# A change to a kernel

A Trainium2 kernel in raw Bass. Each change is traced through the code before it is run; then its result is given, and at the end why.

## The inputs

From the reference program:

~~~python
D_MODEL = 1024
BATCH = 1
SEQ = 512
DEPTH = 1
HEAD_DIM = 64
NSA_HEADS = 8
NSA_KV_HEADS = 2
NSA_REP = NSA_HEADS // NSA_KV_HEADS
CMP_LEN = 32
CMP_STRIDE = 16
CMP_HIDDEN = 256
SLC_LEN = 64
SLC_COUNT = 16
WINDOW = 512
DSA_HEADS = 8
KV_LATENT = 128
IDX_HEADS = 8
IDX_DIM = 64
IDX_TOPK_MAX = 256
N_HEADS_TOTAL = NSA_HEADS + DSA_HEADS
MIX_WIDTH = N_HEADS_TOTAL * HEAD_DIM
N_BUCKETS = 32
BUCKET_EXACT = 16
BUCKET_MAX_DIST = 128
N_EXPERTS = 32
TOP_K = 4
D_EXPERT = D_MODEL
SWIGLU_LIMIT = 7.0
SWIGLU_ALPHA = 1.702
MOE_BLOCK = 128
Q_BLOCK = 128
SLC_Q_BLOCK = 32
FORCE_SCORE = 1e4
LN_EPS = 1e-5
RMS_EPS = 1e-6
DEEPNORM_ALPHA = (2 * DEPTH) ** 0.25
DEEPNORM_BETA = (8 * DEPTH) ** -0.25
IN_COLS = sum(IN_SPLITS)
kernel_name = 'hybrid_nsa_dsa_moe_deepnorm_block'
~~~

The reference program's inputs, by name, type and shape:

~~~text
x: float32 [1, 512, 1024]
c: float32 [1, 1024]
w_ada: float32 [1, 1024, 6144]
b_ada: float32 [1, 6144]
w_in: float32 [1, 1024, 2528]
cmp_k_pos: float32 [1, 32, 64]
cmp_k_w1: float32 [1, 2048, 256]
cmp_k_w2: float32 [1, 256, 64]
cmp_v_pos: float32 [1, 32, 64]
cmp_v_w1: float32 [1, 2048, 256]
cmp_v_w2: float32 [1, 256, 64]
ckv_gain: float32 [1, 128]
kidx_gain: float32 [1, 64]
kidx_bias: float32 [1, 64]
w_uk: float32 [1, 8, 128, 64]
w_uv: float32 [1, 8, 128, 64]
nsa_out_gain: float32 [1, 512]
dsa_out_gain: float32 [1, 512]
rel_bias: float32 [32, 16]
w_out: float32 [1, 1024, 1024]
ln1_gain: float32 [1, 1024]
ln1_bias: float32 [1, 1024]
w_router: float32 [1, 1024, 32]
b_router: float32 [1, 32]
w_gate: float32 [1, 32, 1024, 1024]
b_gate: float32 [1, 32, 1024]
w_up: float32 [1, 32, 1024, 1024]
b_up: float32 [1, 32, 1024]
w_down: float32 [1, 32, 1024, 1024]
b_down: float32 [1, 32, 1024]
ln2_gain: float32 [1, 1024]
ln2_bias: float32 [1, 1024]
~~~

## The kernel

This version passes the check below. Parts that the changes do not touch are left out, as marked.

~~~python
import math
from contextlib import ExitStack
import concourse.bass as bass
import numpy as np
from concourse import mybir
T = 512
D = 1024
P = 128
QT = T // P
KC = D // P
DH = 64
NH = 8
NG = 2
# ... lines 14 to 18 left out
NE = 32
TOPK_EXP = 4
# ... lines 21 to 42 left out
NOWHERE = 4096
C_ID, C_TRI, C_IOTA, C_CMASK, C_CAUS, C_TV, C_W = 0, 128, 256, 384, 512, 640, 644
M_J, M_IOTA, M_TIE, M_THR, M_K, M_PAR, M_E, M_W = 0, 1, 33, 66, 82, 210, 338, 339
FIRST_A, FIRST_B = 0, 1
def build_layer(nc, a, out):
    f32, bf16, i32, u32 = mybir.dt.float32, mybir.dt.bfloat16, mybir.dt.int32, mybir.dt.uint32
    ALU, ACT, AX = mybir.AluOpType, mybir.ActivationFunctionType, mybir.AxisListType
    ds = bass.ds
    ctx = ExitStack()
    with ctx:
        def sb(name, shape, dt=f32):
            return ctx.enter_context(nc.sbuf_tensor(name, shape, dt))
        def sem(name):
            return ctx.enter_context(nc.semaphore(name))
# ... lines 57 to 61 left out
        ringf = ring[:, :, :].rearrange("p a b -> p (a b)")
        hTf = hT[:, :, :].rearrange("p a b -> p (a b)")
        w_in = ringf[:, 0:KC * IN_COLS].rearrange("p (k n) -> p k n", k=KC)
        ada1 = att[:, :].rearrange("p (k n) -> p k n", k=KC)
        def part(first, *shape):
# ... lines 67 to 69 left out
            v = att[:, first:first + n]
# ... lines 71 to 89 left out
        X = pa[:, 2048:4096].rearrange("p (s g t) -> p s g t", s=2, g=NG)
        PT = ringf[:, 16384:19456].rearrange("p (u h n) -> p u h n", u=3, h=2)
# ... lines 92 to 101 left out
        cst = sb("cst", [P, C_W])
        ident = cst[:, C_ID:C_ID + P]
# ... lines 104 to 106 left out
        cbias = sb("cbias", [P, NKK, NH])
# ... lines 108 to 127 left out
        w2 = ringf[:, 20224:20480].rearrange("p (s f d) -> p s f d", s=2, f=2)
        wukv = ringf[:, 20480:21504].rearrange("p (s h d) -> p s h d", s=2, h=NH)
        sel_s = ringf[:, 21504:23040].rearrange("p (q t) -> p q t", q=3)
        E_sb = ringf[0:16, 21504:21504 + EW]
        selm = ringf[:, 23040:23808].bitcast(bf16).rearrange("p (q t) -> p q t", q=3)
        ada_bias = ringf[:, 20480:21504].rearrange("p (u n) -> p u n", u=4)
        rst, msq, rtmp = small[:, 580:584], small[:, 584:588], small[:, 588:592]
        ones = ringf[:, 24096:24224]
        cone = ringf[:, 24320:24576].bitcast(bf16)
        banks = ctx.enter_context(nc.psum_tensor("banks", [P, 8, 512], f32))
        bank = [banks[:, n, :] for n in range(8)]
# ... lines 139 to 141 left out
        w_out = ringf[:, 8192:16384].rearrange("p (k n) -> p k n", k=KC)
        ada_ring = [ringf[:, n * 4096:(n + 1) * 4096].rearrange("p (k n) -> p k n", k=KC) for n in range(4)]
# ... lines 144 to 148 left out
        yt = ringf[:, 16384:18432].rearrange("p (u n) -> p u n", u=2)
        h2 = ringf[:, 18432:20480].rearrange("p (u n) -> p u n", u=2)
        h2T = ringf[:, 20480:21504].rearrange("p (k t) -> p k t", k=KC)
        ada_part = ringf[:, 22016:22784].rearrange("p (u n) -> p u n", u=3)
        w_rt = ringf[:, 23808:24064].rearrange("p (k e) -> p k e", k=KC)
        b_rt = ringf[:, 24064:24096]
        ms = master[:, :, :].rearrange("p a b -> p (a b)")
        cb = cbias[:, :, :].rearrange("p a b -> p (a b)")
        TG = cb[:, 0:198].bitcast(bf16).rearrange("p (q e n) -> p q e n", q=QT, n=3)
        posr = cb[:, 200:332].rearrange("p (q n) -> p q n", q=QT)
        moe_cst = cb[:, 332:365]
        iota4 = moe_cst[:, M_IOTA:M_IOTA + GT].unsqueeze(1).to_broadcast([P, 4, GT])
        TGk = cb[:, 365:377].bitcast(bf16).rearrange("p (q n) -> p q n", q=QT)
        base_i, ends_i, done7_i = cb[:, 377:409].bitcast(i32), cb[:, 445:448].bitcast(i32), cb[:, 413:445].bitcast(i32)
        slot_tok, backv, warm = cb[:, 409:410], cb[:, 410:411], cb[:, 411:412]
        perm_i, done_i = identb[:, 0:64].bitcast(i32), identb[:, 64:128].bitcast(i32)
        land_i = ms[:, 0:NX + 2].bitcast(i32)
        G2 = cst[:, 256:512]
        item_i = cst[:, 512:512 + NXL].bitcast(i32)
        lnst = misc[:, 768:816].rearrange("p (q n) -> p q n", q=QT)
        lnmv = misc[:, 816:824].rearrange("p (q n) -> p q n", q=QT)
        lnr = misc[:, 824:832].rearrange("p (n q) -> p n q", q=QT)
        val = misc[:, 832:840].rearrange("p (n v) -> p n v", v=2)
# ... lines 172 to 177 stand in the diff
        tc = ringf[0:NE, 22272:22272 + M_W - M_TIE]
        tie, thr = tc[:, 0:33], tc[:, M_THR - M_TIE:M_THR - M_TIE + 16]
        kth, parity = tc[:, M_K - M_TIE:M_K - M_TIE + NX], tc[:, M_PAR - M_TIE:M_PAR - M_TIE + NX]
        ecol = tc[:, M_E - M_TIE:M_E - M_TIE + 1]
        steps = ringf[0:NE, 22592:23120].rearrange("p (e k) -> p e k", k=16)
        n33, key = ringf[0:NE, 23120:23153], ringf[0:NE, 23160:23193]
        tA, tB, tC = (ringf[0:NE, 23200 + 32 * n:23232 + 32 * n] for n in range(3))
        ccol = [ringf[0:NE, 23296 + n:23297 + n] for n in range(24)]
        WP = ringf[0:NE, 23328:23408].bitcast(bf16)
        diagG = ringf[0:NE, 23408:23424].bitcast(bf16)
        colsb = ringf[0:NE, 23424:23426].bitcast(bf16)
        Wf = ringf[0:NE, 23440:23568]
        trib = identb
        gcl = cst[:, 0:256]
        sig, ucl = (bank[n][:, 0:256] for n in (5, 6))
        yb, xg = (misc[:, 256 * n:256 * n + 256] for n in range(2))
        hTe = misc[:, 512:768].rearrange("p (k t) -> p k t", k=KC)
# ... lines 195 to 201 left out
        acc = ringf[:, 0:4096].rearrange("p (q n) -> p q n", q=QT)
        ft = ringf[:, 4096:8192].rearrange("p (q n) -> p q n", q=QT)
# ... lines 204 to 211 left out
        def loaded(name):
            if name not in loads:
                loads[name] = sem("ld_" + name)
            return loads[name]
# ... lines 216 to 251 left out
        s_O, s_oev, s_sq = sem("pair_done"), sem("pair_in_sbuf"), sem("squares_ready")
        s_ss, s_rt, s_mix = sem("squares_summed"), sem("inverse_roots_ready"), sem("mix_ready")
# ... lines 254 to 256 left out
        s_cS, s_cSub, s_cExp, s_cN = sem("cmp_logits"), sem("cmp_shifted"), sem("cmp_exp"), sem("cmp_probs")
        s_cT, s_cTev = sem("cmp_T"), sem("cmp_T_in_sbuf")
        s_hTa, s_gsig, s_tab, s_idb = sem("hT_ready_act"), sem("gates_ready"), sem("table_row_ready"), sem("square_bf16_ready")
        s_quart, s_qev = sem("ada_quarters_done"), sem("ada_quarters_in_sbuf")
# ... lines 261 to 267 stand in the diff
        s_free, s_open = sem("ring_part_free"), sem("expert_banks_open")
        s_wg = [sem(f"gate_up{k}_loaded") for k in range(KC)]
        s_wd = [sem(f"down{q}_loaded") for q in range(4)]
        s_bg, s_bd = sem("gate_up_bias_loaded"), sem("down_bias_loaded")
# ... lines 272 to 294 left out
        def half_of(h):
            return slice(h * DH, (h + 1) * DH)
# ... lines 297 to 308 left out
        def _(sp):
            def load(name, dst, src):
                sp.dma_start(dst, src).then_inc(loaded(name), 16)
            def row_load(n, src):
                dst = rows[n] if n < 5 else arena[:, 19 + n, :]
                load("rows", dst, src.to_broadcast([P, D]))
# ... lines 315 to 317 left out
            load("cst", cst[:, :], a["k_cst"])
# ... lines 319 to 330 left out
            with nc.allow_non_contiguous_dma(reason="small vectors with features on partitions"):
# ... lines 332 to 334 left out
                for half in range(2):
                    hs = slice(half * DH, (half + 1) * DH)
# ... lines 337 to 347 left out
            sp.wait_ge(loaded("tab"), 48)
# ... lines 349 to 363 left out
            for s, src in enumerate((kcT, vcT)):
                for g in range(NG):
                    for lp in range(2):
                        sp.dma_start(X[lp * DH:(lp + 1) * DH, s, g, 0:T - 1],
# ... lines 368 to 375 left out
            for n, c in enumerate((2, 4, 3, 5)):
                for j in range(4):
                    c0 = c * D + 256 * j
                    load("ada_bias", ada_bias[32 * j:32 * j + 32, n, :], a["b_ada"][:, c0:c0 + 256].to_broadcast([32, 256]))
            sp.wait_ge(s_sel, 3)
            load("w_rt", w_rt, a["w_router"][0].rearrange("(k p) n -> p k n", p=P))
            load("w_rt", b_rt, a["b_router"].to_broadcast([P, NE]))
# ... lines 383 to 391 left out
            def row_of(first, n):
                return first + n if type(first) is int else ds(first + n, 1)
            def gate_up_load(k, e, first, m):
                dst = arena[:, row_of(first, 2 * k + m), :]
                if type(first) is not int:
                    dst = dst.rearrange("p a n -> p (a n)")
                src = a["w_up" if m else "w_gate"][0, e].rearrange("a (p k) n -> k p (a n)", k=KC)[k]
                sp.dma_start(dst, src).then_inc(s_wg[k], 16)
            def down_load(q, e, first):
                rows2 = slice(first + 16 + 2 * q, first + 18 + 2 * q) if type(first) is int else ds(first + (16 + 2 * q), 2)
# ... lines 402 to 408 left out
            eA, eB = slice(FIRST_A, FIRST_A + 1), slice(FIRST_B, FIRST_B + 1)
            sp.wait_ge(s_quart, 4)
            for k in range(4):
                for m in range(2):
                    gate_up_load(k, eA, 0, m)
# ... lines 414 to 423 left out
            sp.wait_ge(loaded("ada_d"), 16)
# ... lines 425 to 434 left out
            sp.wait_ge(loaded("b_exp"), 48)
            def second(k):
                if k < 4:
                    sp.wait_ge(s_wg[k], 32)
                for m in range(2):
                    gate_up_load(k, eB, 24, m)
            for k in (2, 4, 5, 6, 7):
                second(k)
            def rows_out(q):
                sp.wait_ge(s_h2, q + 1)
                sp.dma_start(h2_rows[q * P:(q + 1) * P, :], h2[:, q % 2, :]).then_inc(s_h2st[q % 2], 16)
                sp.wait_ge(s_x1, q + 1)
# ... lines 447 to 469 stand in the diff
                sp.wait_ge(s_h2st[n], 32)
            sp.wait_ge(s_rT, QT)
            for q in (0, 1):
                down_load(q, eA, 0)
            sp.wait_ge(s_tables, 1)
            for q in (2, 3):
                down_load(q, eA, 0)
# ... lines 477 to 481 left out
            with sp.Fori(2, NE) as x:
# ... lines 483 to 486 left out
                first = b * 24
# ... lines 488 to 490 left out
                for k in range(KC):
                    if k == KC - 1:
# ... lines 493 to 495 left out
                    sp.wait_ge(s_wg[k], x * 32)
                    for m in range(2):
                        gate_up_load(k, e, first, m)
# ... lines 499 to 501 left out
                for q in range(4):
# ... lines 503 to 507 left out
                    down_load(q, e, first)
# ... lines 509 to 519 left out
        def _(pool):
            pool.wait_ge(loaded("cst"), 16)
            nc.gpsimd.memset(cone, 1.0)
            nc.gpsimd.memset(ones, 1.0)
            nc.gpsimd.tensor_copy(identb[:, :], ident).then_inc(s_idb, 1)
            pool.wait_ge(s_X, 16 * 8)
            pool.wait_ge(loaded("small"), 16 * 14)
            nc.gpsimd.memset(blk_pads, 0.0).then_inc(s_blk, 1)
            for s in range(2):
                for g in range(NG):
                    base = X[:, s, g, :]
                    for lh in range(2):
                        v = base[:, 16 * lh:16 * lh + 496].rearrange("p (c l m) -> p l c m", l=8, m=2)[:, :, :, 0]
                        nc.gpsimd.tensor_tensor(
                            blk[s][:, 2 * lh:2 * lh + 2, :, CP * g:CP * g + NCMP], v.rearrange("p (a b) c -> p a b c", b=4),
                            pos2[:, s, 8 * lh:8 * lh + 8].rearrange("p (a b) -> p a b", b=4).unsqueeze(3).to_broadcast([P, 2, 4, NCMP]),
                            ALU.add).then_inc(s_blk, 1)
            own = [0]
            def link(ins):
                own[0] += 1
                ins.then_inc(chain_s["pool"], 1)
                pool.wait_ge(chain_s["pool"], own[0])
            def squares(p):
                pool.wait_ge(s_oev, p + 1)
                n, first = p // 4, p % 4 == 0
                own_sq = sqs[n] if first else sq[:, 2 * n + 1, :]
                if first:
# ... lines 547 to 549 left out
                if p == NH - 1:
# ... lines 551 to 554 left out
            pool.wait_ge(s_cTev, 2)
            for p in range(NH - 1):
                squares(p)
            pool.wait_ge(s_S, 2 * NS)
            nc.gpsimd.tensor_copy(trib[:, :], cst[:, C_TRI:C_TRI + P]).then_inc(s_idb, 1)
# ... lines 560 to 565 stand in the diff
            nc.gpsimd.tensor_scalar(ln1g, ln1g, ALPHA, None, ALU.mult)
            nc.gpsimd.tensor_scalar(ln1b, ln1b, ALPHA, None, ALU.mult).then_inc(s_ab, 1)
            for q in range(QT):
                pool.wait_ge(s_xh, q + 1)
                pool.wait_ge(s_ab, 1)
# ... lines 571 to 614 left out
        def _(pe):
            pe.wait_ge(loaded("tab"), 32)
# ... lines 617 to 620 left out
            for n in range(17):
                last = nc.tensor.matmul(bank[7][:, n * NH:(n + 1) * NH], onehot[:, 384 + 16 * n:384 + 16 * n + P], tab[0:33, 0:NH],
                                        start=True, stop=True)
            last.then_inc(s_cb, 1)
            pe.wait_ge(loaded("x"), 16)
            pe.wait_ge(loaded("cst"), 16)
            def x_transposes(k):
                for q in range(QT):
                    last = nc.tensor.transpose(XB[k][:, q * P:(q + 1) * P],
                                               xn[:, q, k * P:(k + 1) * P], ident)
# ... lines 631 to 638 left out
            for k in range(KC):
                if k % 2 == 0:
                    pe.wait_ge(loaded(f"ada{k // 2}"), 16)
                for c in range(4):
                    last = nc.tensor.matmul(bank[7][32 * c:32 * c + 32, :], siluc[:, k:k + 1].to_broadcast([P, 32]),
                                            ada1[:, k, c * 512:(c + 1) * 512], start=(k == 0), stop=(k == KC - 1))
            last.then_inc(s_quart, 1)
            pe.wait_ge(s_qev, 1)
            for j in range(4):
                last = nc.tensor.transpose(bank[7][:, j * P:(j + 1) * P], ada_rows1[:, j * P:(j + 1) * P], ident)
# ... lines 649 to 659 left out
            def after_projection(i):
                if i == 6:
                    pe.wait_ge(s_nat, 1)
                    for q in range(QT):
                        nc.tensor.transpose(bank[4][:, q * P:(q + 1) * P], nat[:, q, N_CKV:N_CKV + P], ident)
                        last = nc.tensor.transpose(bank[5][:, q * P:(q + 1) * P], kin[:, q, :], ident)
# ... lines 666 to 680 left out
                if i == 14:
# ... lines 682 to 684 left out
                    pe.wait_ge(loaded("w1"), 64)
# ... lines 686 to 708 left out
                if i == 19:
                    pe.wait_ge(s_gTev, 1)
                    pe.wait_ge(s_kvev, 8)
                    pe.wait_ge(loaded("small"), 16 * 14)
# ... lines 713 to 722 left out
            for i, (tr, where, _dst) in enumerate(proj):
                if i in (0, 4, 8, 12, 16):
                    pe.wait_ge(loaded(f"w_in{i // 4}"), 16 * sum(w_in_part(m[1]) == i // 4 for m in W_IN_MOVES))
# ... lines 726 to 745 left out
            def quarters_part(i, m):
                if m == 0:
                    pe.wait_ge(loaded(f"ada{i}"), 48)
# ... lines 749 to 770 left out
            def roots_spread(n):
                pe.wait_ge(s_rt, n + 1)
                for q in range(QT):
                    last = nc.tensor.matmul(bank[4 if n else 7][:, q * P:(q + 1) * P], rst[:, q:q + 1].to_broadcast([P, P]), ident,
                                            start=True, stop=True)
                last.then_inc(s_rb, 1)
            def mixed(q, n, k0, k1):
                for k in range(k0, k1):
                    pe.wait_ge(s_mix, k + 1 if k >= 4 else 4)
                    last = nc.tensor.matmul(YB[q][n][:, :], mixT[:, k, q * P:(q + 1) * P], w_out[:, k, n * 512:(n + 1) * 512],
                                            start=(k == 0), stop=(k == KC - 1))
                if k1 == KC:
                    last.then_inc(s_y, 1)
            def beside(s):
                if s in (6, 8):
                    g = (s - 6) // 2
                    pe.wait_ge(s_cN, g + 1)
                    for q in range(QT):
                        last = nc.tensor.transpose(bank[7 - g][:, q * P:(q + 1) * P], Pc[g][:, q * P:(q + 1) * P], ident)
# ... lines 790 to 794 left out
                if s == 48:
                    pe.wait_ge(loaded("w_out"), 48)
                    mixed(0, 0, 0, 3)
# ... lines 798 to 821 left out
            def transposes(s):
# ... lines 823 to 826 left out
                for half in range(2):
                    for kb in range(q + 1):
                        last = nc.tensor.transpose(bank[3 + half][:, kb * P:(kb + 1) * P], Sb[:, s % 4, half, kb * P:(kb + 1) * P], ident)
                last.then_inc(s_T, 1)
            def outputs(s):
# ... lines 832 to 836 left out
                if begins and p >= 2:
                    pe.wait_ge(s_oev, p - 1)
# ... lines 839 to 848 left out
                if p < 4 and s == last_step(p):
                    pe.wait_ge(s_cTev, 2)
                    rows32 = slice(CP * p, CP * p + CP)
# ... lines 852 to 864 left out
            mixed(0, 1, 0, 2)
            sum_of_squares(1)
            mixed(0, 0, 3, 4)
            mixed(0, 1, 2, 4)
            mixed(1, 0, 0, 1)
            roots_spread(1)
            mixed(1, 0, 1, 4)
            for n in range(2):
                mixed(0, n, 4, KC)
# ... lines 874 to 907 stand in the diff
                    nc.tensor.matmul(bank[5][:, q * NE:(q + 1) * NE], trib[:, :] if q2 == q else cone[:, 0:P], selb[:, q2, :],
                                     start=(q2 == 0), stop=(q2 == q))
            for q in range(QT):
                nc.tensor.matmul(bank[6][0:NE, 0:NE], cone[:, 0:NE], selb[:, q, :], start=(q == 0), stop=(q == QT - 1))
            for q in range(QT):
                last = nc.tensor.matmul(bank[6][0:NE, NE:NE + 1], selb[:, q, :], cone[:, 0:1], start=(q == 0), stop=(q == QT - 1))
# ... lines 914 to 916 left out
            last.then_inc(s_open, 1)
            def slots():
                for q in range(QT):
                    last = nc.tensor.matmul(bank[4][:, 0:6], OH[:, q, :], TGk[:, q, :], start=(q == 0), stop=(q == QT - 1))
# ... lines 921 to 927 stand in the diff
            nc.tensor.matmul(bank[6][0:1, 384:416], colsb[:, 2:3], WP[:, NX:NX + NE], start=True, stop=True)
            nc.tensor.matmul(bank[6][0:1, 416:448], colsb[:, 3:4], WP[:, NX:NX + NE], start=True, stop=True).then_inc(s_pos, 1)
            def strip(j):
                return slice(GT * j, GT * j + GT)
            def quarter(j):
                return slice(256 * j, 256 * j + 256)
            def two(v):
                return v.rearrange("p (m n) -> p m n", m=2)
            def gate_up(b, k, landed):
                pe.wait_ge(s_wg[k], landed)
                for j in range(4):
                    last = nc.tensor.matmul(two(bank[2 * b][strip(j), :]), hTe[:, k, :],
                                            arena[:, 24 * b + 2 * k:24 * b + 2 * k + 2, quarter(j)],
                                            start=False, stop=(k == KC - 1), skip_group_check=True)
                last.then_inc(s_a if k == KC - 1 else s_gu, 1)
# ... lines 943 to 959 left out
            pe.wait_ge(loaded("cst"), 48)
            pe.wait_ge(s_gb, 1)
            pe.wait_ge(s_xe, 1)
            for k in range(KC):
# ... lines 964 to 1011 left out
        def _(act):
            act.wait_ge(loaded("bada"), 32)
            nc.scalar.activation(siluc, cT, ACT.Sigmoid).then_inc(s_silu, 1)
            act.wait_ge(s_quart, 1)
            nc.scalar.activation(ada_rows1, bank[7][:, :], ACT.Copy).then_inc(s_qev, 1)
            act.wait_ge(s_adaT, 2)
            for k in (1, 3, 5, 7):
                act.wait_ge(s_xT, k + 1)
                nc.scalar.activation(hT[:, k, :], XB[k][:, :], ACT.Identity, bias=adaT[:, k:k + 1],
                                     scale=adaT[:, 8 + k:9 + k]).then_inc(s_hTa, 1)
            def projected(i):
# ... lines 1023 to 1026 left out
                nc.scalar.activation(dst, src, ACT.Copy, scale=1.0 if sc is None else sc).then_inc(s_pev[1], 1)
# ... lines 1028 to 1033 left out
            def after_projection(i):
# ... lines 1035 to 1041 left out
                if i == 7:
                    act.wait_ge(s_ctr, 1)
                    act.wait_ge(loaded("small"), 16 * 14)
                    nc.scalar.activation(ckvT, bank[4][:, :], ACT.Copy, scale=ckvg).then_inc(s_cev, 1)
                    nc.scalar.activation(kiT, bank[5][:, :], ACT.Identity, scale=kig, bias=kib).then_inc(s_cev, 1)
# ... lines 1047 to 1049 left out
                if i in (13, 17):
                    for j in range(4):
                        act.wait_ge(s_kv, j + 1 if i == 13 else j + 5)
                        nc.scalar.activation((kdT if i == 13 else vd)[:, j, :], bank[4 + j][:, :], ACT.Copy).then_inc(s_kvev, 1)
# ... lines 1054 to 1062 left out
                if i == 18:
                    act.wait_ge(s_gT, 1)
                    nc.scalar.activation(geluT, bank[4][:, 0:256].rearrange("p (f n) -> p f n", f=2), ACT.Copy).then_inc(s_gTev, 1)
                if i == 19:
                    act.wait_ge(s_cmp, 1)
                    nc.scalar.activation(kcmpT[:, :], bank[5][:, 0:CP], ACT.Copy)
                    nc.scalar.activation(vc4, bank[4][:, 0:P].rearrange("p (g d) -> p g d", g=NG), ACT.Copy).then_inc(s_cmpev, 1)
# ... lines 1070 to 1073 left out
            def pair_out(p):
# ... lines 1075 to 1078 left out
                nc.scalar.activation(mixT[:, p, :], bank[5 + p % 2][:, :], ACT.Copy).then_inc(s_oev, 1)
            def beside(s):
                if s in (2, 4):
                    g = (s - 2) // 2
                    act.wait_ge(s_cSub, g + 1)
                    nc.scalar.activation(Pc[g], Pc[g], ACT.Exp, scale=-1.0).then_inc(s_cExp, 1)
                if s in (7, 9):
                    g = (s - 7) // 2
                    act.wait_ge(s_cT, g + 1)
                    nc.scalar.activation(PcT[g], bank[7 - g][:, :], ACT.Copy).then_inc(s_cTev, 1)
                for p in range(NH - 1):
                    if s == last_step(p) + 4:
                        pair_out(p)
            for s in range(NS + 2):
                if s < NS:
                    n = (STEPS[s][2] + 1) * P
                    for u in (2 * s, 2 * s + 1):
                        act.wait_ge(s_ttr, u + 1)
                        nc.scalar.activation(Sb[:, s % 4, u % 2, 0:n], Sb[:, s % 4, u % 2, 0:n], ACT.Exp, scale=-1.0, bias=umin[:, u:u + 1],
                                             accum_out=usum[:, u:u + 1]).then_inc(s_exp, 1)
                beside(s)
                if s >= 2:
# ... lines 1101 to 1103 left out
                        act.wait_ge(s_PV, s - 4)
                    nc.scalar.activation(PT[:, (s - 2) % 3, :, 0:n], banks[:, 3:5, 0:n], ACT.Copy).then_inc(s_Tev, 1)
            pair_out(NH - 1)
            def h2T_evac(q):
# ... lines 1108 to 1126 stand in the diff
                nc.scalar.activation(sig, gcl, ACT.Sigmoid, scale=1.702).then_inc(s_sig, 1)
            act.wait_ge(s_tables, 1)
            n_items = act.value_load(ends_i[0:1, 0:1], min_val=NE, max_val=NX)
            sigmoid(1, 1)
# ... lines 1131 to 1137 left out
            def link(ins):
                own[0] += 1
                ins.then_inc(chain_s["act"], 1)
                act.wait_ge(chain_s["act"], own[0])
            def root(q, scale):
                nc.scalar.activation(lnr[:, 0, q:q + 1], lnr[:, 0, q:q + 1], ACT.Sqrt, scale=scale).then_inc(s_lr, 1)
            for q in range(1, QT):
                act.wait_ge(s_al[q], 16)
                link(nc.scalar.activation(ft[:, q, :], acc[:, q, :], ACT.Copy, accum_out=lnst[:, q, 0:1]))
                link(nc.scalar.activation(lnmv[:, q, 0:1], lnst[:, q, 0:1], ACT.Copy, scale=-1.0 / D))
# ... lines 1148 to 1150 left out
                link(nc.scalar.activation(ft[:, q, :], acc[:, q, :], ACT.Square, bias=lnmv[:, q, 0:1], accum_out=lnst[:, q, 1:2]))
                link(nc.scalar.activation(lnr[:, 0, q:q + 1], lnst[:, q, 1:2], ACT.Copy, scale=1.0 / D, bias=1e-5))
                root(q, 1.0)
        @block.vector
        def _(dve):
            own = [0]
            def link(ins):
                own[0] += 1
                ins.then_inc(chain_s["dve"], 1)
                dve.wait_ge(chain_s["dve"], own[0])
            dve.wait_ge(loaded("tab"), 32)
# ... lines 1162 to 1170 left out
            nc.vector.tensor_copy(cbias[:, 25:41, :], bank[7][:, 0:128].rearrange("p (n h) -> p n h", h=NH))
            nc.vector.tensor_copy(cbias[:, 41:NKK, :], bank[7][:, 128:136].unsqueeze(1).to_broadcast([P, NKK - 41, NH])).then_inc(s_cbsb, 1)
            dve.wait_ge(s_ada, 1)
            dve.wait_ge(loaded("bada"), 32)
# ... lines 1175 to 1184 left out
            for i in range(0, 8, 2):
# ... lines 1186 to 1189 left out
                if i == 2:
# ... lines 1191 to 1204 left out
                    nc.vector.tensor_scalar(wis, nat[:, :, N_WI:N_WI + NH], 8 ** -0.5 * DH ** -0.5, None, ALU.mult)
                    dve.wait_ge(s_sqrt, 2)
                    nc.vector.reciprocal(rs4, rs4)
                    link(nc.vector.reciprocal(rk4, rk4))
                    for q in range(QT):
                        c = nat[:, q, N_CKV:N_CKV + P]
                        nc.vector.tensor_scalar(c, c, rs4[:, q:q + 1], None, ALU.mult)
                        for half in range(2):
                            last = nc.vector.tensor_scalar(kin[:, q, half * DH:(half + 1) * DH], nat[:, q, N_KI:N_KI + DH],
                                                           mv[:, q, 0:1], rk4[:, q:q + 1], ALU.subtract, ALU.mult)
# ... lines 1215 to 1217 left out
            def index_scores(q):
# ... lines 1219 to 1233 left out
                link(nc.vector.tensor_tensor(sel_s[:, q - 1, q * P:(q + 1) * P], sel_s[:, q - 1, q * P:(q + 1) * P],
                                             cst[:, C_CAUS:C_CAUS + P], ALU.add))
# ... lines 1236 to 1261 left out
            dve.wait_ge(loaded("tab"), 48)
# ... lines 1263 to 1270 left out
            def biased(s, half):
                b, p, q = STEPS[s]
                n, u = (q + 1) * P, 2 * s + half
                if half == 0:
                    dve.wait_ge(loaded(f"master{p % 2}"), 32 * (p // 2 + 1))
# ... lines 1276 to 1298 left out
            def cmp_shift(g):
                dve.wait_ge(s_cS, 1)
                cb = bass.AP(tensor=cbias[:, :, :].tensor, offset=31 * NH + 4 * g,
                             ap=[list(cbias[:, :, :].ap[0]), [8 * NH, QT], [1, 4], [-NH, CP]])
                link(nc.vector.tensor_tensor(quads(Pc[g]), quads(bank[7 - g][:, :]), cb, ALU.add))
                link(nc.vector.tensor_reduce(cm[:, 0, :, :], quads(Pc[g]), AX.X, ALU.min))
                nc.vector.tensor_tensor(quads(Pc[g]), quads(Pc[g]), cm[:, 0, :, :].unsqueeze(3).to_broadcast([P, QT, 4, CP]),
                                        ALU.subtract).then_inc(s_cSub, 1)
            def cmp_sum(g):
                dve.wait_ge(s_cExp, g + 1)
                cmask = cst[:, C_CMASK:C_CMASK + QT * CP].rearrange("p (q c) -> p q c", q=QT).unsqueeze(2).to_broadcast([P, QT, 4, CP])
                link(nc.vector.tensor_tensor(quads(Pc[g]), quads(Pc[g]), cmask, ALU.mult))
                link(nc.vector.tensor_reduce(cm[:, 1, :, :], quads(Pc[g]), AX.X, ALU.add))
            def cmp_weight(g):
                link(nc.vector.scalar_tensor_tensor(cm[:, 2, :, :], cm[:, 1, :, :], 0.0, cm[:, 1, :, :], ALU.is_equal, ALU.add))
                link(nc.vector.reciprocal(cm[:, 3, :, :], cm[:, 2, :, :]))
                gates = gsig[:, :, 12 * g:12 * g + 12].rearrange("p q (j b) -> p q j b", b=3)[:, :, :, 0]
                link(nc.vector.tensor_tensor(cm[:, 3, :, :], cm[:, 3, :, :], gates, ALU.mult))
                nc.vector.tensor_tensor(quads(Pc[g]), quads(Pc[g]), cm[:, 3, :, :].unsqueeze(3).to_broadcast([P, QT, 4, CP]),
                                        ALU.mult).then_inc(s_cN, 1)
            def quarters_used(n):
                dve.wait_ge(loaded("ada_bias"), 256)
# ... lines 1321 to 1323 left out
            def mean_squares(n):
                dve.wait_ge(s_ss, n + 1)
                link(nc.vector.tensor_scalar(msq, bank[3 if n else 7][:, 0:QT], 1.0 / 512, 1e-6, ALU.mult, ALU.add))
                link(nc.vector.tensor_scalar(rst.bitcast(i32), msq.bitcast(i32), -0.5, float(0x5f3759df), ALU.mult, ALU.add))
            def newton(last):
# ... lines 1329 to 1331 left out
                if last:
                    ins.then_inc(s_rt, 1)
                else:
                    link(ins)
            def scaled(n, first, end):
                dve.wait_ge(s_rb, n + 1)
                for k in range(4 * n + first, 4 * n + end):
# ... lines 1339 to 1355 left out
            for s in range(NS + 1):
                if s < NS:
                    biased(s, 0)
                if s >= 1:
                    dve.wait_ge(s_exp, 2 * s)
                    own[0] += 1
                    nc.vector.reciprocal(rsum[:, 2 * s - 2:2 * s], usum[:, 2 * s - 2:2 * s]).then_inc(chain_s["dve"], 1)
# ... lines 1363 to 1371 left out
            scaled(1, 0, 4)
            def statistics(src, q):
                for half in range(2):
                    last = nc.vector.bn_stats(lnst[:, q, half * 6:(half + 1) * 6], src[:, half * 512:(half + 1) * 512])
# ... lines 1376 to 1385 stand in the diff
                link(nc.vector.tensor_scalar(sel[:, q, :], lg[:, q, :], m8[:, q, 3:4], 0.0, ALU.is_gt, ALU.add, accum_out=rsm[:, 1, q:q + 1]))
                nc.vector.tensor_scalar(rsm[:, 2, q:q + 1], rsm[:, 1, q:q + 1], -1.0, float(TOPK_EXP), ALU.mult, ALU.add)
                link(nc.vector.tensor_tensor_scan(cum4[:, q, :], cone[:, 0:NE], eq4[:, q, :], 0.0, ALU.mult, ALU.add))
                link(nc.vector.scalar_tensor_tensor(cum4[:, q, :], cum4[:, q, :], rsm[:, 2, q:q + 1], eq4[:, q, :], ALU.is_le, ALU.mult))
                link(nc.vector.tensor_tensor(sel[:, q, :], sel[:, q, :], cum4[:, q, :], ALU.add))
                nc.vector.tensor_copy(selb[:, q, :], sel[:, q, :]).then_inc(s_selb, 1)
# ... lines 1392 to 1397 stand in the diff
                    dve.wait_ge(s_h2, q - 1)
                for half in range(2):
                    hs = slice(half * 512, (half + 1) * 512)
                    dve.wait_ge(s_y, 2 * q + half + 1)
                    last = nc.vector.tensor_tensor(t[:, hs], YB[q][half][:, :], g1r[:, hs], ALU.mult)
                last.then_inc(s_yrd, 1)
                dve.wait_ge(s_yrd, q + 1)
# ... lines 1405 to 1407 left out
                link(nc.vector.reciprocal(lnr[:, 1, q:q + 1], lnr[:, 0, q:q + 1]))
                nc.vector.tensor_scalar(t, t, lnmv[:, q, 0:1], lnr[:, 1, q:q + 1], ALU.subtract, ALU.mult).then_inc(s_xh, 1)
                dve.wait_ge(s_xh, q + 1)
                if q == 0:
                    dve.wait_ge(s_ab, 1)
                if q >= 2:
                    dve.wait_ge(s_h2st[q % 2], 16)
# ... lines 1415 to 1424 stand in the diff
            def activations_transposed(ready, free):
                dve.wait_ge(s_act, ready)
                dve.wait_ge(s_c, free)
                nc.vector.transpose(actT, gcl.rearrange("p (t q c) -> p q c t", q=4, c=2)).then_inc(s_at, 1)
            def one_hot(e):
                for q in range(QT):
                    nc.vector.tensor_scalar(OH[:, q, :].rearrange("p (j t) -> p j t", j=4), iota4, posr[:, q, e], backv, ALU.subtract, ALU.is_equal)
                nc.vector.tensor_scalar(backv, backv, -0.5 * GT, None, ALU.add)
                nc.vector.tensor_copy(TGk[:, :, 3:6], TG[:, :, e, :].rearrange("p q a n -> p q (a n)")).then_inc(s_oh, 1)
            def moved_on(summed, before, after, weighted):
                dve.wait_ge(s_idx, summed)
                dve.wait_ge(s_ws, before)
                nc.vector.tensor_copy(held, val[:, 0:3, :]).then_inc(s_val, 1)
                dve.wait_ge(s_val, after)
                dve.wait_ge(s_yb, weighted)
                nc.vector.tensor_copy(val[:, 1:4, :], held).then_inc(s_ws, 1)
            def slot_values(done, after):
                dve.wait_ge(s_rtm, done)
                nc.vector.tensor_reduce(val[:, 0, 1:2], bank[4][:, 3:6], AX.X, ALU.add)
                nc.vector.tensor_reduce(slot_tok, bank[4][:, 0:3], AX.X, ALU.add).then_inc(s_val, 1)
                dve.wait_ge(s_val, after)
                nc.vector.tensor_scalar(idx_g, slot_tok, 4.0, moe_cst[:, M_J:M_J + 1], ALU.mult, ALU.add)
                nc.vector.tensor_scalar(val[:, 0, 0:1], slot_tok, 4.0, moe_cst[:, M_J:M_J + 1], ALU.mult, ALU.add).then_inc(s_idx, 1)
            def scatter_indices(moved, landed):
                dve.wait_ge(s_ws, moved)
                dve.wait_ge(s_sc, landed)
                nc.vector.tensor_copy(idx_s, val[:, 3, 0:1]).then_inc(s_ix, 1)
            def weighted(b, moved, free):
                dve.wait_ge(s_ws, moved)
                dve.wait_ge(s_sc, free)
                nc.vector.scalar_tensor_tensor(yb, bank[2 * b + 1][:, 0:256], val[:, 3, 1:2], G2, ALU.mult, ALU.mult).then_inc(s_yb, 1)
# ... lines 1456 to 1462 left out
                dve.wait_ge(s_yb, read)
                dve.sem_inc(s_dpast, 1)
                nc.vector.stream_shuffle(bank[2 * b + 1][:, 0:256], brow[:, b, 512:768], [1] * GT).then_inc(s_db, 1)
            def load_of(m):
# ... lines 1467 to 1497 stand in the diff
            dve.sem_inc(s_pr, 1)
            dve.sem_inc(s_act, 1)
            dve.sem_inc(s_c, 1)
            dve.sem_inc(s_yb, 2)
            dve.wait_ge(s_pos, 1)
            link(nc.vector.scalar_tensor_tensor(cum4, bank[5][:, 0:128].rearrange("p (q e) -> p q e", q=QT), 1e4, sel, ALU.add, ALU.mult))
            link(nc.vector.tensor_scalar(cum4, cum4, -1e4, None, ALU.add))
            nc.vector.tensor_copy(posr[:, :, FIRST_A], cum4[:, :, FIRST_A])
            link(nc.vector.tensor_scalar(posr[:, :, FIRST_B], cum4[:, :, FIRST_B], 0.5 * GT, None, ALU.add))
            one_hot(slice(FIRST_A, FIRST_A + 1))
# ... lines 1508 to 1511 left out
            one_hot(slice(FIRST_B, FIRST_B + 1))
            moved_on(1, 1, 2, 2)
            (rank, cum, total, inA1, sumA, gap, fill, inA, turn, second, place, nA, before, rest, start, pos, nB, pairs, ending,
# ... lines 1515 to 1519 left out
            def row_of(col, dst):
                link(nc.vector.transpose(dst, col.to_broadcast([NE, NE])))
            link(nc.vector.tensor_tensor(steps, bank[6][0:NE, 0:NE + 1].unsqueeze(2).to_broadcast([NE, NE + 1, 16]),
                                         thr.unsqueeze(1).to_broadcast([NE, NE + 1, 16]), ALU.is_gt))
            link(nc.vector.tensor_reduce(n33, steps, AX.X, ALU.add))
            link(nc.vector.tensor_scalar(n33, n33, 1.0, None, ALU.max))
            nc.vector.tensor_reduce(total, n_row, AX.X, ALU.add)
            link(nc.vector.scalar_tensor_tensor(key, n33, float(NE), tie, ALU.mult, ALU.add))
            nc.vector.tensor_scalar(tB, key_row, key_col, 0.0, ALU.is_gt, ALU.add, accum_out=rank)
            link(nc.vector.tensor_scalar(tA, key_row, key_col, None, ALU.is_ge))
            total_where(tA, cum)
            link(nc.vector.tensor_scalar(inA1, cum, 2.0, total, ALU.mult, ALU.is_le))
            row_of(inA1, tA)
            total_where(tA, sumA)
            link(nc.vector.scalar_tensor_tensor(gap, total, 0.5, sumA, ALU.mult, ALU.subtract))
            link(nc.vector.tensor_scalar(fill, rank, gap, float(NE - 1), ALU.add, ALU.is_ge))
# ... lines 1536 to 1555 left out
            nc.vector.tensor_scalar(diagG, ident[0:NE, 0:NE], start, None, ALU.mult)
            nc.vector.tensor_scalar(WP[:, NX:NX + NE], kth[:, 0:NE], pos, None, ALU.is_equal)
# ... lines 1558 to 1562 left out
            nc.vector.scalar_tensor_tensor(WP[:, 0:NX], parity, second, Wf, ALU.is_equal, ALU.mult).then_inc(s_selb, 1)
# ... lines 1564 to 1569 left out
            nc.vector.tensor_scalar(item_i[0:1, 0:NX], bank[6][0:1, 64:64 + NX], float(NE), None, ALU.add)
            nc.vector.tensor_scalar(perm_i[0:1, :], bank[6][0:1, 64 + NX:64 + NX + NE], float(NE), None, ALU.add)
# ... lines 1572 to 1575 left out
            nc.vector.scalar_tensor_tensor(posr[:, :, 0:NE], bank[5][:, 128:160].unsqueeze(1).to_broadcast([P, QT, NE]), 16.0, cum4,
# ... lines 1577 to 1579 left out
            one_hot(expert_of(slice(2, 3)))
# ... lines 1581 to 1616 left out
            dve.wait_ge(loaded("rows"), 112)
# ... lines 1618 to 1627 left out
def constants():
# ... lines 1629 to 1636 left out
    cst = np.zeros((P, C_W), np.float32)
# ... lines 1638 to 1671 left out
~~~

## The check

Each version is built for the chip and then run in the instruction-level simulator with its race detector on. The run must end, and the outputs must be finite and agree with the reference within bounds. A version can fail by a data race, a semaphore race, a deadlock, NaN or inf, wrong values, a read of memory that it has not written, or a refusal by the build. The simulator fills memory that was never written with NaN and refuses most reads of bytes that still belong to an earlier tile.

## Change 1, to the kernel above

~~~diff
--- before.py
+++ after.py
@@ -172,6 +172,7 @@
         held = misc[:, 840:846].rearrange("p (n v) -> p n v", v=2)
         idx_g, idx_s = misc[:, 846:847].bitcast(u32), misc[:, 847:848].bitcast(u32)
         lg, sel, eq4, cum4, ex4 = (ringf[:, 21504 + 128 * n:21632 + 128 * n].rearrange("p (q e) -> p q e", q=QT) for n in range(5))
+        fresh = ringf[:, 23568:23696].rearrange("p (q e) -> p q e", q=QT)
         selb = ringf[:, 22144:22208].bitcast(bf16).rearrange("p (q e) -> p q e", q=QT)
         m8 = ringf[:, 22208:22240].rearrange("p (q n) -> p q n", q=QT)
         rsm = ringf[:, 22240:22272].rearrange("p (n q) -> p n q", q=QT)
@@ -261,7 +262,7 @@
         s_y, s_yrd = sem("w_out_done"), sem("y_used")
         s_lv, s_lr, s_xh, s_h2, s_h2st = sem("ln_var"), sem("ln_root"), sem("xhat_ready"), sem("h2_ready"), [sem(f"h2_stored{n}") for n in range(2)]
         s_ab, s_x1 = sem("ln_rows_ready"), sem("x1_ready")
-        s_rT, s_rTev, s_rl, s_rlv, s_rex, s_rnm = sem("h2_transposed"), sem("h2T_in_sbuf"), sem("router_logits"), sem("router_logits_used"), sem("router_exp"), sem("router_max")
+        s_rT, s_rTev, s_rl, s_rex, s_rnm = sem("h2_transposed"), sem("h2T_in_sbuf"), sem("router_logits"), sem("router_exp"), sem("router_max")
         s_selb, s_pos, s_tables = sem("selected_ready"), sem("positions_done"), sem("tables_ready")
         s_zero, s_zst = sem("zero_ready"), sem("moe_output_begun")
         s_gb, s_db = sem("gate_up_bias_in_bank"), sem("down_bias_in_bank")
@@ -447,23 +448,23 @@
                 sp.dma_start(acc_rows[q * P:(q + 1) * P, :], x1[:, q, :]).then_inc(s_zst, 16)
             rows_out(0)
             rows_out(1)
-            sp.wait_ge(s_free, 1)
+            rows_out(2)
             sp.wait_ge(s_idb, 2)
             load("cst", moe_cst, a["k_moe"][:, 0:M_TIE])
             load("cst", tc, a["k_moe"][0:NE, M_TIE:M_W])
             sp.wait_ge(s_mix, 8)
+            sp.wait_ge(s_free, 1)
+            for k in range(4, KC):
+                sp.wait_ge(s_wg[k], 32)
+                for m in range(2):
+                    gate_up_load(k, eA, 0, m)
+            rows_out(3)
             for b, e in enumerate((eA, eB)):
                 if b:
                     sp.wait_ge(s_bg, 16)
                     sp.wait_ge(s_bd, 16)
                 bias_load(s_bg, 0, 512, e, b)
                 bias_load(s_bd, 512, 768, e, b)
-            for k in range(4, KC):
-                sp.wait_ge(s_wg[k], 32)
-                for m in range(2):
-                    gate_up_load(k, eA, 0, m)
-            rows_out(2)
-            rows_out(3)
             for k in (0, 1, 3):
                 second(k)
             for n in range(2):
@@ -560,6 +561,9 @@
             squares(NH - 1)
             pool.wait_ge(loaded("rows"), 80)
             pool.wait_ge(s_PV, NS)
+            pool.wait_ge(s_rt, 2)
+            link(nc.gpsimd.memset(fresh, 1.0))
+            nc.gpsimd.memset(fresh[:, :, 0:1], 0.0)
             link(nc.gpsimd.tensor_tensor(h2[:, 0, :], ln1b, sc2r, ALU.mult))
             nc.gpsimd.tensor_tensor(sc2r, sc2r, ln1g, ALU.mult)
             link(nc.gpsimd.tensor_tensor(sh2r, sh2r, h2[:, 0, :], ALU.add))
@@ -874,34 +878,38 @@
             mixed(1, 1, 0, 4)
             for n in range(2):
                 mixed(1, n, 4, KC)
-            def router(q):
+            def router_transposes(q):
                 pe.wait_ge(s_h2, q + 1)
-                if q:
-                    pe.wait_ge(s_rTev, 2 * q)
+                if q >= 2:
+                    pe.wait_ge(s_rTev, 2 * q - 2)
+                b = 3 if q % 2 else 5
                 for k in range(KC):
-                    last = nc.tensor.transpose(bank[5 + k // 4][:, (k % 4) * P:(k % 4 + 1) * P], h2[:, q % 2, k * P:(k + 1) * P], ident)
+                    last = nc.tensor.transpose(bank[b + k // 4][:, (k % 4) * P:(k % 4 + 1) * P], h2[:, q % 2, k * P:(k + 1) * P], ident)
                 last.then_inc(s_rT, 1)
+            def router_logits(q):
                 pe.wait_ge(s_rTev, 2 * q + 2)
-                if q:
-                    pe.wait_ge(s_rlv, q)
                 for k in range(KC):
-                    last = nc.tensor.matmul(bank[7][:, 0:NE], h2T[:, k, :], w_rt[:, k, :], start=(k == 0), stop=(k == KC - 1))
+                    last = nc.tensor.matmul(bank[7][:, q * NE:(q + 1) * NE], h2T[:, k, :], w_rt[:, k, :], start=(k == 0), stop=(k == KC - 1))
                 last.then_inc(s_rl, 1)
-            for q in range(2, QT):
-                if q == 3:
-                    pe.wait_ge(s_yrd, 2)
-                for n in range(2):
-                    mixed(q, n, 0, KC)
-                if q == 2:
-                    pe.wait_ge(loaded("w_rt"), 32)
-                    pe.wait_ge(s_oev, NH)
-                    router(0)
+            for n in range(2):
+                mixed(2, n, 0, KC)
+            pe.wait_ge(s_yrd, 2)
+            mixed(3, 0, 0, KC)
+            pe.wait_ge(loaded("w_rt"), 32)
+            pe.wait_ge(s_oev, NH)
+            router_transposes(0)
+            mixed(3, 1, 0, KC)
             pe.wait_ge(s_y, 2 * QT)
             pe.sem_inc(s_free, 1)
-            router(1)
-            router(2)
-            router(3)
-            pe.wait_ge(s_selb, QT)
+            router_logits(0)
+            pe.wait_ge(s_yrd, 3)
+            router_transposes(1)
+            router_transposes(2)
+            for q in (1, 2):
+                router_logits(q)
+            router_transposes(3)
+            router_logits(3)
+            pe.wait_ge(s_selb, 2)
             pe.wait_ge(s_idb, 2)
             for q in range(QT):
                 for q2 in range(q + 1):
@@ -921,7 +929,7 @@
                 last.then_inc(s_rtm, 1)
             pe.wait_ge(s_oh, 1)
             slots()
-            pe.wait_ge(s_selb, QT + 1)
+            pe.wait_ge(s_selb, 3)
             nc.tensor.matmul(bank[5][:, 128:160], cone[0:NE, 0:P], diagG, start=True, stop=True)
             nc.tensor.matmul(bank[6][0:1, 64:224], colsb[:, 0:1], WP, start=True, stop=True)
             nc.tensor.matmul(bank[6][0:1, 224:384], colsb[:, 1:2], WP, start=True, stop=True)
@@ -1108,19 +1116,20 @@
                 act.wait_ge(s_rT, q + 1)
                 if q:
                     act.wait_ge(s_rl, q)
+                b = 3 if q % 2 else 5
                 for n in range(2):
-                    nc.scalar.activation(h2T[:, 4 * n:4 * n + 4, :], bank[5 + n][:, :].rearrange("p (k t) -> p k t", k=4), ACT.Copy).then_inc(s_rTev, 1)
+                    nc.scalar.activation(h2T[:, 4 * n:4 * n + 4, :], bank[b + n][:, :].rearrange("p (k t) -> p k t", k=4), ACT.Copy).then_inc(s_rTev, 1)
             for q in range(QT):
-                if q >= 2:
-                    h2T_evac(q - 2)
+                if q == QT - 1:
+                    h2T_evac(0)
                 act.wait_ge(s_lv, q + 1)
                 nc.scalar.activation(lnr[:, 0, q:q + 1], lnr[:, 0, q:q + 1], ACT.Sqrt).then_inc(s_lr, 1)
-            h2T_evac(2)
-            for q in range(QT):
-                if q == QT - 1:
-                    h2T_evac(3)
-                act.wait_ge(s_rnm, q + 1)
-                nc.scalar.activation(ex4[:, q, :], lg[:, q, :], ACT.Exp, bias=rsm[:, 0, q:q + 1]).then_inc(s_rex, 1)
+            for q in (1, 2, 3):
+                h2T_evac(q)
+            act.wait_ge(s_rnm, 1)
+            nc.scalar.activation(ex4[:, 0:3, :], ex4[:, 0:3, :], ACT.Exp).then_inc(s_rex, 1)
+            act.wait_ge(s_rnm, 2)
+            nc.scalar.activation(ex4[:, 3, :], lg[:, 3, :], ACT.Exp, bias=rsm[:, 0, 3:4]).then_inc(s_rex, 1)
             def sigmoid(read, free):
                 act.wait_ge(s_gdr, read)
                 act.wait_ge(s_pr, free)
@@ -1376,10 +1385,28 @@
                 link(last)
                 link(nc.vector.bn_aggr(lnmv[:, q, :], lnst[:, q, :].rearrange("p (a b) -> p a b", a=2)))
                 return nc.vector.tensor_scalar(lnr[:, 0, q:q + 1], lnmv[:, q, 1:2], 1e-5, None, ALU.add)
+            def choices():
+                dve.wait_ge(s_rl, 3)
+                qs, n = slice(0, 3), 3
+                lgs, chosen, equal, cum = lg[:, qs, :], sel[:, qs, :], eq4[:, qs, :], cum4[:, qs, :]
+                link(nc.vector.tensor_tensor(lgs, bank[7][:, 0:n * NE].rearrange("p (q e) -> p q e", q=n), b_rt.unsqueeze(1).to_broadcast([P, n, NE]), ALU.add))
+                for q in range(n):
+                    last = nc.vector.max(m8[:, q, :], lg[:, q, :])
+                link(last)
+                fourth = m8[:, qs, 3:4].to_broadcast([P, n, NE])
+                nc.vector.tensor_tensor(ex4[:, qs, :], lgs, m8[:, qs, 0:1].to_broadcast([P, n, NE]), ALU.subtract).then_inc(s_rnm, 1)
+                nc.vector.tensor_tensor(equal, lgs, fourth, ALU.is_equal)
+                link(nc.vector.tensor_tensor(chosen, lgs, fourth, ALU.is_gt))
+                link(nc.vector.tensor_reduce(rsm[:, 1, qs], chosen, AX.X, ALU.add))
+                link(nc.vector.tensor_tensor_scan(cum4[:, qs, :].rearrange("p q e -> p (q e)"), fresh[:, qs, :].rearrange("p q e -> p (q e)"),
+                                                  equal.rearrange("p q e -> p (q e)"), 0.0, ALU.mult, ALU.add))
+                link(nc.vector.tensor_tensor(cum, cum, rsm[:, 1, qs].unsqueeze(2).to_broadcast([P, n, NE]), ALU.add))
+                link(nc.vector.scalar_tensor_tensor(cum, cum, float(TOPK_EXP), equal, ALU.is_le, ALU.mult))
+                link(nc.vector.tensor_tensor(chosen, chosen, cum, ALU.add))
+                nc.vector.tensor_copy(selb[:, qs, :], chosen).then_inc(s_selb, 1)
             def choice(q):
                 dve.wait_ge(s_rl, q + 1)
-                nc.vector.tensor_tensor(lg[:, q, :], bank[7][:, 0:NE], b_rt, ALU.add).then_inc(s_rlv, 1)
-                dve.wait_ge(s_rlv, q + 1)
+                link(nc.vector.tensor_tensor(lg[:, q, :], bank[7][:, q * NE:(q + 1) * NE], b_rt, ALU.add))
                 link(nc.vector.max(m8[:, q, :], lg[:, q, :]))
                 nc.vector.tensor_scalar(rsm[:, 0, q:q + 1], m8[:, q, 0:1], -1.0, None, ALU.mult).then_inc(s_rnm, 1)
                 nc.vector.tensor_scalar(eq4[:, q, :], lg[:, q, :], m8[:, q, 3:4], None, ALU.is_equal)
@@ -1392,6 +1419,15 @@
             dve.wait_ge(loaded("x"), 32)
             dve.wait_ge(loaded("rows"), 80)
             for q in range(QT):
+                if q == 3:
+                    nc.vector.memset(TG, 0.0)
+                    nc.vector.memset(posr, -1e4)
+                    nc.vector.memset(TGk, -float(NOWHERE))
+                    nc.vector.memset(val, 0.0)
+                    link(nc.vector.memset(backv, 0.0))
+                    for q2 in range(QT):
+                        nc.vector.tensor_copy(TGk[:, q2, 0:1], cst[:, C_TV:C_TV + 1])
+                        nc.vector.memset(TGk[:, q2, 1:2], float(P * q2))
                 t = yt[:, q % 2, :]
                 if q >= 2:
                     dve.wait_ge(s_x1, q - 1)
@@ -1415,10 +1451,7 @@
                     dve.wait_ge(s_rT, q - 1)
                 link(nc.vector.tensor_tensor(h2[:, q % 2, :], t, sc2r, ALU.mult))
                 nc.vector.tensor_tensor(h2[:, q % 2, :], h2[:, q % 2, :], sh2r, ALU.add).then_inc(s_h2, 1)
-                if q == 1:
-                    dve.wait_ge(loaded("w_rt"), 32)
-                if q >= 2:
-                    choice(q - 2)
+            dve.wait_ge(loaded("w_rt"), 32)
             def rows_transposed(landed):
                 dve.wait_ge(s_g, landed)
                 nc.vector.transpose(hTe, xg.rearrange("p (t k) -> p k t", k=KC)).then_inc(s_xe, 1)
@@ -1467,31 +1500,17 @@
                 return dve.value_load(land_i[0:1, ds(m, 1)], min_val=0, max_val=NE - 1) * 16 + 16
             def expert_of(k):
                 return ds(dve.value_load(item_i[0:1, k], min_val=0, max_val=NE), 1)
-            nc.vector.memset(TG, 0.0)
-            nc.vector.memset(posr, -1e4)
-            nc.vector.memset(TGk, -float(NOWHERE))
-            nc.vector.memset(val, 0.0)
-            link(nc.vector.memset(backv, 0.0))
-            for q in range(QT):
-                nc.vector.tensor_copy(TGk[:, q, 0:1], cst[:, C_TV:C_TV + 1])
-                nc.vector.memset(TGk[:, q, 1:2], float(P * q))
-            def weights(first, end):
-                dve.wait_ge(s_rex, end)
-                qs = slice(first, end)
-                link(nc.vector.tensor_tensor(ex4[:, qs, :], ex4[:, qs, :], sel[:, qs, :], ALU.mult))
-                link(nc.vector.tensor_reduce(rsm[:, 3, qs], ex4[:, qs, :], AX.X, ALU.add))
-                link(nc.vector.reciprocal(rsm[:, 4, qs], rsm[:, 3, qs]))
-                for q in range(first, end):
-                    last = nc.vector.tensor_scalar(ex4[:, q, :], ex4[:, q, :], rsm[:, 4, q:q + 1], None, ALU.mult)
-                link(last)
-                for n in range(3):
-                    link(nc.vector.tensor_copy(TG[:, qs, 0:NE, n], ex4[:, qs, :]))
-                    if n < 2:
-                        link(nc.vector.tensor_tensor(ex4[:, qs, :], ex4[:, qs, :], TG[:, qs, 0:NE, n], ALU.subtract))
-            choice(2)
-            weights(0, 3)
+            choices()
             choice(3)
-            weights(3, 4)
+            dve.wait_ge(s_rex, 2)
+            link(nc.vector.tensor_tensor(ex4, ex4, sel, ALU.mult))
+            link(nc.vector.tensor_reduce(rsm[:, 3, :], ex4, AX.X, ALU.add))
+            link(nc.vector.reciprocal(rsm[:, 4, :], rsm[:, 3, :]))
+            link(nc.vector.tensor_tensor(ex4, ex4, rsm[:, 4, :].unsqueeze(2).to_broadcast([P, QT, NE]), ALU.mult))
+            for n in range(3):
+                link(nc.vector.tensor_copy(TG[:, :, 0:NE, n], ex4))
+                if n < 2:
+                    link(nc.vector.tensor_tensor(ex4, ex4, TG[:, :, 0:NE, n], ALU.subtract))
             dve.wait_ge(loaded("cst"), 48)
             nc.vector.tensor_copy(idx_s, moe_cst[:, M_J:M_J + 1])
             dve.sem_inc(s_ws, 1)
~~~

### Trace

1. Hunks in order.
- `fresh` = `ringf[:, 23568:23696]`, new SBUF view.
- `s_rlv` removed.
- SP: `rows_out(2)` moves up; `s_free` wait and gate_up loads 4..7 move before `rows_out(3)` and the bias loads.
- Pool: wait `s_rt >= 2`, two memsets of `fresh`.
- PE: `router` split; transposes use banks 5,6 (even q) or 3,4 (odd q); logits go to `bank[7][:, q*32:(q+1)*32]`; new order; `s_selb` waits 4→2 and 5→3.
- ACT: evacuation reordered with bank `b`; two Exp calls instead of four.
- DVE: new `choices()`; `choice` uses `link`; the `TG/posr/TGk/val/backv` memsets move to the start of q == 3; `weights` merged.

2. `fresh` bytes. `Wf` ends at 23568 and `w_rt` starts at 23808, so neither overlaps. `selm` covers 23040:23808 and does. Is it still read? Pool waits `s_PV >= NS` and `s_rt >= 2` before the memset, and both come after the attention steps. The lines that read `selm` are left out.

3. The two memsets overlap in column 0 of each q. The first is wrapped in `link`, so the second waits for its completion. DVE reads `fresh` in `choices()`. The second memset has no increment; the next pool instruction is linked, and `s_ab` is incremented later on `tensor_scalar(ln1b...)`. DVE waits `s_ab >= 1` at q == 0, long before `choices()`. The Trainium skill, "GPSIMD Engine Reference", says each core runs its own share in order and an instruction completes when all eight cores are done. A later completion therefore covers the memset. The same page warns about reads of partitions another core wrote; no pool instruction reads `fresh`.

4. Semaphore counts.
- `s_selb`: `choices` gives 1, `choice(3)` 2, the `WP` write 3; PE waits 2 and 3.
- `s_rnm`: 1 from `choices`, 2 from `choice(3)`; ACT waits 1, 2.
- `s_rex`: two increments; DVE waits 2.
- `s_rTev`: two per evacuation, total 8; the largest wait is 8.
All have one producer engine and matching totals.

5. Order of PE, ACT and DVE, tested for a cycle.
- T0 needs `s_h2 >= 1`, which needs `s_y >= 2` and sqrt 0, both available. `mixed(3,1)` follows.
- ACT: sqrt 0,1,2, evac 0, sqrt 3. Sqrt 2 needs `s_y >= 6`, done before T0. Evac 0 needs `s_rT >= 1`.
- L0 needs `s_rTev >= 2`, given by evac 0. Then `s_yrd >= 3`, T1 (`s_h2 >= 2`), T2 (`s_h2 >= 3`, `s_rTev >= 2`).
- DVE at q = 2 waits `s_rT >= 1` and `s_h2st[0] >= 16`; at q = 3, `s_rT >= 2`, from T1. Sqrt 3 needs `s_lv >= 4`, incremented before that wait.
- L1 needs evac 1, which follows sqrt 3 and needs `s_rT >= 2`, `s_rl >= 1`. Evac 2 needs `s_rl >= 2`; L2 needs `s_rTev >= 6`; T3 needs `s_h2 >= 4`, `s_rTev >= 4`; evac 3 needs `s_rT >= 4`, `s_rl >= 3`; L3 needs 8.
- SP: `rows_out(2)` needs `s_h2 >= 3`, which depends on `rows_out(0)` only. `s_h2 >= 4` depends on `rows_out(1)`.
Every wait is reachable.

6. `h2T` has one buffer. Evac q waits `s_rl >= q`, so L(q-1) has finished reading it. Banks 5,6 are reused by T2 after evac 0 (`s_rTev >= 2`), banks 3,4 by T3 after evac 1 (`>= 4`). T1's first use of banks 3,4 waits `s_yrd >= 3`. Whether `YB[3]` lies there is decided by the `YB` definition, which is left out.

7. Bank 7. PE order after L2 is T3, then L3. DVE: `choices()` begins `dve.wait_ge(s_rl, 3)` and then reads `bank[7][:, 0:96]`. L3 writes `bank[7][:, 96:128]` on all 128 partitions. What orders L3 after that read?
- L3 waits only `s_rTev >= 8`. Evac 3 waits `s_rT >= 4` and `s_rl >= 3`.
- T3 waits `s_h2 >= 4`, which DVE increments at the end of the q = 3 trip, before `choices()`.
- ACT meets `s_rnm` only after evac 3.
- The old guard `pe.wait_ge(s_rlv, q)` is removed, with no replacement.
No semaphore chain leads from the DVE read to L3. In the other direction the read waits for 3, not 4. The two accesses are unordered. The columns are disjoint, but the Trainium skill, "PSUM — Partial Sum Buffer", says two engines on one bank and quadrant collide even at different addresses, and that guards go by bank, not address. In time the read starts directly after L2 and is short, while L3 waits for eight transposes and two copies, so an actual overlap is unlikely. The missing order is present on every schedule. L3's `start=True` clears bits, not data, so columns 0:96 keep their values.

8. Later accesses to bank 7. `choice(3)` reads 96:128 after `s_rl >= 4`, so it is ordered behind L3. L1 and L2 precede the read through `s_rl >= 3`.

9. Later PE writes to banks 5,6 wait `s_selb >= 2`, which follows `s_rl >= 4`, hence evac 2 and evac 3.

10. Chains inside `choices()`. `lgs` is linked before `max`; the last `max` is linked before `m8` is read; `equal` is covered by the link on `chosen`, which follows it in the in-order DVE queue. ACT's in-place Exp on `ex4[:, 0:3]` waits `s_rnm >= 1`, and DVE next touches `ex4` after `s_rex >= 2`. `ex4[:, 3]` is written by the second Exp before that read. The only PSUM input is one operand of the first add.

11. Values. The scan multiplies the state by `fresh`, which is 0 at e = 0, so the count restarts per q. The test `cum + count_gt <= 4` equals the old `cum <= 4 - count_gt`. `exp(lg - max)` matches the old biased form.

12. Moved memsets. `TG`, `posr`, `TGk`, `backv` alias `cbias`, read in the attention phase on DVE itself with linked steps since. `val` is `misc[832:840]`, just past `lnr` (824:832). `backv` is 410, outside `TGk` (365:377). The link on `backv` orders the `TGk` fill before its column writes. SP's `moe_cst` load goes to 332:365, disjoint from these, and now follows `s_h2 >= 3` and `s_mix >= 8`. The `tc` load at 22272 overlaps `ada_part` (22016:22784) and `sel_s`, both used earlier; their readers are partly left out. The gate_up loads 4..7 still wait `s_free`.

13. Weighing. Counts, liveness and arithmetic close. The one open fault is step 7: a DVE read and a PE write of bank 7 with no ordering either way, after removal of `s_rlv`. The byte ranges are disjoint, so a check by address alone would let the run pass; the Trainium skill does not say at what granularity the detector works. The hardware rule is per bank and quadrant, and the gap is structural. The forecast is a PSUM bank conflict between `choices()` and `router_logits(3)`.

Verdict before the run: it fails with a data race (chance of passing: 36 in 100).

### Result

The version failed with a data race.

~~~text
PsumBankConflict: PSUM bank conflict (core 0): PE WRITE(banks) and the earlier DVE READ(banks) both use PSUM bank 7, partitions 0-31, and nothing orders them: the earlier instruction is DVE instruction #643 and engine PE is only synchronized with DVE instructions through #642.
Prior Instruction I-4681 : DVE TensorTensor wait:S[router_logits]>=3 out=[dt.float32@arena_set+21504:[[49152, 128], [1, 96]]] in=[dt.float32@banks_set+3584:[[4096, 128], [1, 96]], dt.float32@arena_set+24064:[[49152, 128], [0, 3], [1, 32]]] op=AluOpType.add  update:S[own_dve]++1
Current Instruction I-2503 :  PE Matmult wait:S[h2T_in_sbuf]>=8 out=[dt.float32@banks_set+3680:[[4096, 128], [1, 32]]] in=[dt.float32@arena_set+23808:[[49152, 128], [1, 32]], dt.float32@arena_set+20480:[[49152, 128], [1, 128]]] start_tensor_calc=True stop_tensor_calc=False tile_size=(128, 128) tile_position=(0, 0) 
~~~

## Trying a fix

Step 7 found this: I-4681, the first add of `choices()` (DVE #643), reads bank 7; I-2503, the first matmul of `router_logits(3)`, waits only `h2T_in_sbuf` 8. Removing `s_rlv` left that gap. PE needs a completion after the add; the existing `s_rnm` increment supplies one.

~~~diff
--- before.py
+++ after.py
@@ -909,4 +909,5 @@
                 router_logits(q)
             router_transposes(3)
+            pe.wait_ge(s_rnm, 1)
             router_logits(3)
             pe.wait_ge(s_selb, 2)
~~~

The increment of `s_rnm` to 1 sits on a subtract that follows the linked bank-7 add, so the wait orders L3 after the read. `choices()` needs only `s_rl` 3, given before this wait, so no cycle arises. The second increment needs `s_rl` 4 and falls after the wait. The remaining risk is a second fault in left-out owners of `selm`, `ada_part` or `YB`, which the first failure could have hidden. Chance of passing: 86 in 100.

The patched version passed the check.

The run confirms that the wait orders the pair; the patched version was not run on a chip. The patch cures the fault and keeps the change's batching. It gives up some overlap: `router_logits(3)` now also waits for the three `max` operations and the `ex4` subtract. An increment of its own on the first add would suffice, as would `dve.wait_ge(s_rl, 4)` in `choices()`, at the cost of its start before the q = 3 logits. Neither alternative was run.

## Why change 1 failed

The rule comes from the Trainium skill, "PSUM — Partial Sum Buffer": two engines must not use one bank × 32-partition quadrant at once, even at disjoint columns. In the earlier kernel `pe.wait_ge(s_rlv, q)` held each logits matmul after the first behind DVE's read of the previous ones.

On a chip, an overlap in time raises `PSUM_COLLISION` and can corrupt the read. Whether this pair overlaps there is not run.

The trace in hindsight. Step 7 decided it. Step 12's order for the `moe_cst` load holds, but not through SP's own wait: `sp.wait_ge(s_mix, 8)` stands after that load. On SP the load follows `rows_out(2)` and `s_idb >= 2`. It comes after `s_mix >= 8` only indirectly, because `s_h2 >= 3` needs `s_y >= 6` and `mixed` waits for `s_mix >= 8` at k = 7. Step 1 was loose: the `s_free` wait already stood before `rows_out(3)` and the bias loads, and the change moved it later, past the two `cst` loads. The gate_up loads 4..7 also stood before `rows_out(3)` already; their place before the bias loads is new. Neither point bears on the fault. The message settles step 13's doubt: between two engines in PSUM the detector works per bank and quadrant, not per address. Step 7's remark that an overlap is unlikely was a timing guess, not run. Steps 2 (`selm` readers), 5 (the `s_lv` increment), 6 (`YB` banks) and 12 (readers under `tc`) rested on left-out lines. The patched version keeps those lines, so the simulator finds no fault in them; that says nothing of the chip.

To carry over. When a change packs several matmul results into disjoint columns of one PSUM bank and drops the "result used" semaphore, check that every access to that bank by another engine is ordered, one way or the other, against every matmul into the same bank and quadrant. Disjoint columns do not replace that order.
